# A change to a kernel

A Trainium2 kernel in raw Bass for eight cores. Each change is traced through the code before it is run; then its result is given, and at the end why.

## The inputs

From the reference program:

~~~python
D_MODEL = 1024
BATCH = 16
SEQ = 4096
DEPTH = 2
MOBA_HEADS = 8
MOBA_HEAD_DIM = D_MODEL // 16
MOBA_WIDTH = MOBA_HEADS * MOBA_HEAD_DIM
MOBA_BLOCK = 256
MOBA_TOP_BLOCKS = 3
MOBA_QUERY_BLOCK = 128
ROPE_THETA = 500000.0
ROPE_DIM = MOBA_HEAD_DIM // 4
GLA_HEADS = 4
GLA_KEY_DIM = D_MODEL // 8
GLA_VAL_DIM = D_MODEL // 8
GLA_K_WIDTH = GLA_HEADS * GLA_KEY_DIM
GLA_V_WIDTH = GLA_HEADS * GLA_VAL_DIM
GLA_GATE_RANK = 16
GLA_GATE_TAU = 16.0
GLA_CHUNK = 64
N_BRANCHES = 2
IN_SPLITS = (MOBA_WIDTH, MOBA_WIDTH, MOBA_WIDTH, GLA_K_WIDTH, GLA_K_WIDTH, GLA_V_WIDTH, GLA_V_WIDTH, GLA_GATE_RANK, D_MODEL, D_MODEL)
IN_COLS = 3 * MOBA_WIDTH + 2 * GLA_K_WIDTH + 2 * GLA_V_WIDTH + GLA_GATE_RANK + N_BRANCHES * D_MODEL
FFN_DIM = 7 * D_MODEL // 2
N_EXPERTS = 8
TOP_K = 2
EXPERT_DIM = 7 * D_MODEL // 2
MOE_TOKEN_BLOCK = 1024
N_DENSE_LAYERS = (DEPTH + 1) // 2
N_MOE_LAYERS = DEPTH // 2
DEEPNORM_ALPHA = (2 * DEPTH) ** 0.25
DEEPNORM_BETA = (8 * DEPTH) ** -0.25
def setup_inputs(seed: int = 0) -> dict:
    key = jax.random.key(seed)
    ks = jax.random.split(key, 20)
    def nrm(k, shape, scale):
        return jax.random.normal(k, shape, jnp.float32) * scale
    return {
        "x": nrm(ks[0], (BATCH, SEQ, D_MODEL), 1.0),
        "w_in": nrm(ks[1], (DEPTH, D_MODEL, IN_COLS), D_MODEL ** -0.5),
        "w_gla_gate_up": nrm(ks[2], (DEPTH, GLA_GATE_RANK, GLA_K_WIDTH), GLA_GATE_RANK ** -0.5),
        "b_gla_gate": nrm(ks[3], (DEPTH, GLA_K_WIDTH), 0.1),
        "gla_norm_g": 1.0 + nrm(ks[4], (DEPTH, GLA_V_WIDTH), 0.02),
        "w_branch_a": nrm(ks[5], (DEPTH, MOBA_WIDTH, D_MODEL), MOBA_WIDTH ** -0.5 * DEEPNORM_BETA),
        "w_branch_b": nrm(ks[6], (DEPTH, GLA_V_WIDTH, D_MODEL), GLA_V_WIDTH ** -0.5 * DEEPNORM_BETA),
        "w_out": nrm(ks[7], (DEPTH, D_MODEL, D_MODEL), D_MODEL ** -0.5 * DEEPNORM_BETA),
        "ln_mix_g": 1.0 + nrm(ks[8], (DEPTH, D_MODEL), 0.02),
        "ln_mix_b": nrm(ks[9], (DEPTH, D_MODEL), 0.02),
        "ffn_w_gate": nrm(ks[10], (N_DENSE_LAYERS, D_MODEL, FFN_DIM), D_MODEL ** -0.5),
        "ffn_w_up": nrm(ks[11], (N_DENSE_LAYERS, D_MODEL, FFN_DIM), D_MODEL ** -0.5),
        "ffn_w_down": nrm(ks[12], (N_DENSE_LAYERS, FFN_DIM, D_MODEL), FFN_DIM ** -0.5 * DEEPNORM_BETA),
        "moe_w_router": nrm(ks[13], (N_MOE_LAYERS, D_MODEL, N_EXPERTS), D_MODEL ** -0.5),
        "moe_w_gate": nrm(ks[14], (N_MOE_LAYERS, N_EXPERTS, D_MODEL, EXPERT_DIM), D_MODEL ** -0.5),
        "moe_w_up": nrm(ks[15], (N_MOE_LAYERS, N_EXPERTS, D_MODEL, EXPERT_DIM), D_MODEL ** -0.5),
        "moe_w_down": nrm(ks[16], (N_MOE_LAYERS, N_EXPERTS, EXPERT_DIM, D_MODEL), EXPERT_DIM ** -0.5 * DEEPNORM_BETA),
        "ln_ffn_g": 1.0 + nrm(ks[17], (DEPTH, D_MODEL), 0.02),
        "ln_ffn_b": nrm(ks[18], (DEPTH, D_MODEL), 0.02),
    }
~~~

## The kernel

This version passes the check below. Parts that the changes do not touch are left out, as marked.

~~~python
import math
from contextlib import ExitStack
import numpy as np
import concourse.bass as bass
import concourse.mybir as mybir
from concourse.bass_utils import run_bass_kernel_spmd
F32 = mybir.dt.float32
BF16 = mybir.dt.bfloat16
I32 = mybir.dt.int32
AF = mybir.ActivationFunctionType
ALU = mybir.AluOpType
AX = mybir.AxisListType
D = 1024
DEPTH = 2
MH, MD = 8, 64
MBLK = 256
GH, GK = 4, 128
FF = 3584
NE = 8
# ... lines 20 to 22 left out
G = 512
NEG = -240000.0
# ... lines 25 to 55 left out
class Sched:
# ... lines 57 to 59 left out
        self.ops = {e: [] for e in ENGS}
        self.nsem = 0
        self.all_res = []
        self.live_streams = []
        self.free_streams = {"pool": [], "sp": []}
    def res(self, name):
        r = Res(name)
        self.all_res.append(r)
        return r
    def _newsem(self, name):
        self.nsem += 1
        return self.stack.enter_context(self.nc.semaphore(f"{name[:40]}_{self.nsem}"))
# ... lines 72 to 99 left out
    def op(self, eng, fn, reads=(), writes=()):
# ... lines 101 to 105 left out
        st = Stream(name)
        st.sem = self._newsem(name[:48])
        return st
    def dma(self, q, out, in_, reads=(), writes=(), sres=None, load=True, stream=None, fn=None):
        o = Op(q, fn if fn is not None else (lambda e: e.dma_start(out=out, in_=in_)))
        o.is_dma = True
        st = stream if stream is not None else (sres.stream_w if load else sres.stream_r)
        if stream is None and (st is None or st.count >= DMA_EPOCH or st.q != q):
            fl = self.free_streams[q]
            while fl and fl[-1].count >= DMA_EPOCH - 64:
                fl.pop()
            if fl:
                st = fl.pop()
            else:
                st = Stream(sres.name + ("_w" if load else "_r"))
                st.sem = self._newsem(st.name[:48])
                st.q = q
            self.live_streams.append(st)
            if load:
                sres.stream_w = st
            else:
                sres.stream_r = st
        st.count += 1
        o.stream = st
        o.dval = st.count * 16
        self._collect(o, reads, writes)
# ... lines 132 to 138 stand in the diff
            self.op(e, lambda e_: e_.drain(), reads=(), writes=allr)
        for r in allr:
            r.stream_w = None
            r.stream_r = None
        for st in self.live_streams:
            self.free_streams[st.q].append(st)
        self.live_streams = []
    def emit(self, final_tokens=()):
        nc = self.nc
        esems = {}
        for e in ENGS:
            cnt = 0
            ep = 0
            for o in self.ops[e]:
# ... lines 153 to 160 left out
                if (e, ep) not in esems:
                    esems[(e, ep)] = self._newsem(f"s_{e}_{ep}")
# ... lines 163 to 202 left out
def block_table():
    tab = {}
    n = 0
    def add(key):
        nonlocal n
        tab[key] = n
        n += 1
    for l in range(DEPTH):
        for name, _ in INP:
# ... lines 212 to 232 left out
    def __init__(self, S=4096, NSEQ=2, layers=(0, 1), do_mix=True, do_ffn=True, dbg=False, parts="AB", skip=()):
        self.S = S
        self.NSEQ = NSEQ
        self.T = S * NSEQ
        self.layers = layers
        self.do_mix = do_mix
        self.do_ffn = do_ffn
        self.dbg = dbg
        self.parts = parts
        self.sparse = True
        self.skip = set(skip)
def build_program(cfg):
    S_, NSEQ, T = cfg.S, cfg.NSEQ, cfg.T
    NG = S_ // G
    NTS = S_ // 128
    NBK = S_ // MBLK
    nc = bass.Bass("TRN2", target_bir_lowering=False)
    def din(name, shape, dt=F32):
        return nc.dram_tensor(name, list(shape), dt, kind="ExternalInput").ap()
# ... lines 252 to 294 left out
    wsc_d = nc.dram_tensor("wsc", [BASE_M, 128, 4096], BF16, kind="Internal").ap()
# ... lines 296 to 299 left out
    wsc = _W()
    x1s = nc.dram_tensor("x1s", [T, D], F32, kind="Internal").ap()
    xs1 = nc.dram_tensor("xs1", [T, D], F32, kind="Internal").ap()
    yas = nc.dram_tensor("yas", [T // G, 128, 4, G], BF16, kind="Internal").ap()
    xts = nc.dram_tensor("xts", [T // G, 128, 8, G], BF16, kind="Internal").ap()
# ... lines 305 to 307 left out
    if cfg.dbg:
        NGT = T // G
        for nm, shp in (("ya", [NGT, 128, 4, 512]), ("ybT", [NGT, 128, 4, G]), ("yaT", [NGT, 128, 4, G]), ("QT", [NGT, 128, MH, G]),
                        ("mT", [NGT, 128, 8, G]), ("BT", [NGT, 16, MH, G])):
            dbg_t[nm] = nc.dram_tensor("dbg_" + nm, shp, BF16, kind="ExternalOutput").ap()
    with ExitStack() as top:
        S = Sched(nc, top)
        r_wsc = [S.res(f"wsc{i}") for i in range(NBLKS)]
        r_x1s = [S.res(f"x1s{i}") for i in range(T // G)]
        r_xs1 = [S.res(f"xs1{i}") for i in range(T // G)]
        r_yas = [S.res(f"yas{i}") for i in range(T // G)]
# ... lines 319 to 329 stand in the diff
            b = tab[key]
            if view == "c8":
                dst = wsc[b].rearrange("p (c n) -> p c n", c=8)
                s = src.rearrange("(c p) n -> p c n", p=128)
            elif view == "c4":
                dst = wsc[b].rearrange("p (c n) -> p c n", c=4)
                s = src.rearrange("(c p) n -> p c n", p=128)
            elif view == "d":
                for half in range(2):
                    dst = wsc[b][:, half * 2048:(half + 1) * 2048].rearrange("p (c n) -> p c n", c=4)
                    s = src[:, half * 512:(half + 1) * 512].rearrange("(c p) n -> p c n", p=128)
                    pre["ops"].append(S.dma("pool", dst, s, writes=[r_wsc[b]] if half else [], sres=r_wsc[b], load=True, stream=pre["st"]))
                return
            elif view == "lg":
                dst = wsc[b][:, 0:128].rearrange("p (c n) -> p c n", c=8)
                s = src.rearrange("(c p) n -> p c n", p=128)
            pre["ops"].append(S.dma("pool", dst, s, writes=[r_wsc[b]], sres=r_wsc[b], load=True, stream=pre["st"]))
        def prepass_layer(l):
# ... lines 348 to 374 stand in the diff
            return st.enter_context(nc.sbuf_tensor(f"{name}_{sbn['n']}", list(shape), dt))
        psb = [top.enter_context(nc.psum_tensor(f"ps{i}", [128, 512], F32)) for i in range(8)]
        r_ps = [S.res(f"ps{i}") for i in range(8)]
        identb = sb(top, "identb", [128, 128], BF16)
        r_ident = S.res("ident")
        S.dma("pool", identb[:], c_ident, writes=[r_ident], sres=r_ident)
        lgR = sb(top, "lgR", [128, T // 128, NE], F32)
# ... lines 382 to 408 left out
        def MM(out, lhsT, rhs, start, stop, R, W, **kw):
            S.op("pe", lambda e: e.matmul(out, lhsT=lhsT, rhs=rhs, start=start, stop=stop, **kw), reads=R, writes=W)
        def TR(out, in_, ident, R, W):
            S.op("pe", lambda e: e.transpose(out=out, in_=in_, identity=ident), reads=R, writes=W)
        def ACT(out, in_, func, R, W, **kw):
            S.op("act", lambda e: e.activation(out=out, in_=in_, func=func, **kw), reads=R, writes=W)
        def V(eng, meth, R, W, **kw):
            S.op(eng, lambda e: getattr(e, meth)(**kw), reads=R, writes=W)
# ... lines 417 to 434 left out
            ACT(stt[:, ks, 14], stt[:, ks, 14], AF.Sqrt, [r_st], [r_st])
        def ln_coef(stt, r_st, ks):
            V("dve", "reciprocal", [r_st], [r_st], out=stt[:, ks, 14], in_=stt[:, ks, 14])
            V("dve", "scalar_tensor_tensor", [r_st], [r_st], out=stt[:, ks, 15], in0=stt[:, ks, 12], scalar=-1.0, in1=stt[:, ks, 14],
              op0=ALU.mult, op1=ALU.mult)
        def ln_apply(x, r_x, stt, r_st, k, gb, bb, r_gb, out, r_out):
# ... lines 441 to 448 stand in the diff
            def cload(st, name, shape, dt, src, q="pool"):
                t = sb(st, name, shape, dt)
                r = S.res(name)
                S.dma(q, t[:], src, reads=[r_ident], writes=[r], sres=r)
                return t, r
            with ExitStack() as st:
              if "A" in cfg.parts:
                  wqkv = []
                  for name in ("qm", "km", "vm"):
                      off = dict(INP)[name]
                      wqkv.append(cload(st, "w_" + name, [128, 8, 512], BF16, w_in[l][:, off:off + 512].rearrange("(c p) n -> p c n", p=128)))
                  cc, r_cc = cload(st, "cc", [128, NTS, 16], F32, c_cc.rearrange("(t p) k -> p t k", p=128), q="sp")
                  ss, r_ss = cload(st, "ss", [128, NTS, 16], F32, c_ss.rearrange("(t p) k -> p t k", p=128), q="sp")
                  cmb, r_cmb = cload(st, "cmb", [128, 128], BF16, c_cmb[0][:, 0:128])
                  onesb = sb(st, "onesb", [128, 1], BF16)
                  r_ones = S.res("onesb")
                  V("pool", "memset", [], [r_ones], ap=onesb[:], constant=1.0)
                  KT = sb(st, "KT", [80, MH, S_], BF16)
                  r_KT = [S.res(f"KT{g}") for g in range(NG)]
# ... lines 468 to 470 left out
                  for h in range(1, MH):
                      rr = S.res(f"oh{h}")
                      S.dma("sp", KT[64:80, h, :], KT[64:80, 0, :], reads=[r_oh], writes=[rr], sres=rr)
                      r_ohc.append(rr)
                  VA = sb(st, "VA", [128, NTS, 4, 192], BF16)
                  r_VA = [S.res(f"VA{g}") for g in range(NG)]
                  for g in range(NG):
                      V("pool", "memset", [], [r_VA[g]], ap=VA[:, g * 4:(g + 1) * 4, :, 64:128], constant=1.0)
                  kmT = sb(st, "kmT", [80, MH, 16], BF16)
                  r_kmT = S.res("kmT")
                  xf = [sb(st, f"xf{i}", [128, D], F32) for i in range(2)]
                  r_xf = [S.res(f"xf{i}") for i in range(2)]
                  xb = [sb(st, f"xb{i}", [128, D], BF16) for i in range(2)]
# ... lines 484 to 493 stand in the diff
                  for i in range(2):
                      V("dve", "memset", [], r_QTs[i] + r_BTs[i], ap=QTs[i][64:80, :, :], constant=0.0)
                  gsb = sb(st, "gsb", [128, 3, 128], F32)
# ... lines 497 to 504 stand in the diff
                  r_rp = S.res("rp")
# ... lines 506 to 593 stand in the diff
                          for h in range(MH):
                              MM(pg[:, h * 16:(h + 1) * 16], QTb[:, h, t * 128:(t + 1) * 128], kmT[:, h, :], True, True,
                                 [r_QTb[t], r_BTb[t], r_kmT], [r_ps[pgi]])
                          g0 = gsb[:, 0, :]
                          g1 = gsb[:, 1, :]
                          e1 = gsb[:, 2, :]
                          V("dve", "tensor_tensor", [r_ps[pgi], r_pmt], [r_gsb], out=g0, in0=pg, in1=pmt[:, bb_, 0, :], op=ALU.mult)
                          V("dve", "tensor_tensor", [r_gsb, r_pmt], [r_gsb], out=g0, in0=g0, in1=pmt[:, bb_, 1, :], op=ALU.add)
                          g03 = g0.rearrange("p (h j) -> p h j", h=MH)
                          g13 = g1.rearrange("p (h j) -> p h j", h=MH)
                          e13 = e1.rearrange("p (h j) -> p h j", h=MH)
                          src3 = g03
                          for k in range(3):
                              V("dve", "tensor_reduce", [r_gsb], [r_gm], out=gm[:, k, :], in_=src3, axis=AX.X, op=ALU.max)
                              if k == 2:
                                  break
                              mb = gm[:, k, :].unsqueeze(2).broadcast_to([128, MH, 16])
                              V("dve", "tensor_tensor", [r_gsb, r_gm], [r_gsb], out=e13, in0=src3, in1=mb, op=ALU.is_ge)
                              V("dve", "scalar_tensor_tensor", [r_gsb], [r_gsb], out=g13, in0=e13, scalar=-BIG, in1=src3,
                                op0=ALU.mult, op1=ALU.add)
                              src3 = g13
                          mb = gm[:, 2, :].unsqueeze(2).broadcast_to([128, MH, 16])
# ... lines 616 to 636 stand in the diff
                          n = G - q0
                          si = PST[ring["st"] % len(PST)]
                          ring["st"] += 1
                          MM(psb[si][:, 0:n], KT[:, h, c * 128:(c + 1) * 128], QTb[:, h, q0:G], True, gk != g,
                             [r_KT[gk], r_oh] + r_ohc + r_QB, [r_ps[si]])
                          if gk == g:
                              MM(psb[si][:, 0:128], identb[:], cmb[:], False, True, [r_ident, r_cmb], [r_ps[si]])
                          pi = ring["pt"] % NPT
                          ring["pt"] += 1
                          ACT(PT[pi][:, 0:n], psb[si][:, 0:n], AF.Exp, [r_ps[si]], [r_PT[pi]], scale=1.0 / 8.0)
                          slots[(h, c)] = (pi, q0, n)
                      def emit_pv(h, c):
                          gk = c // 4
                          hh, pr = h % 2, h // 2
                          PACC = PACCS[hh]
                          acc = psb[PACC]
                          pi, q0, n = slots.pop((h, c))
                          MM(acc[:, q0:G], VA[:, c, pr, hh * 64:hh * 64 + 128], PT[pi][:, 0:n], c == 0, c == nch - 1,
# ... lines 655 to 663 stand in the diff
                          if pre is not None:
# ... lines 665 to 690 stand in the diff
                  set_ring(st, 6)
                  uu, r_uu = cload(st, "uu_B", [128, 128], F32, c_u)
                  tri, r_tri = cload(st, "tri_B", [128, 128], F32, c_tri)
                  lnm_g, r_lng = cload(st, "lnm_g_B", [128, D], F32, ln_mg[l].partition_broadcast(128))
                  lnm_b, r_lnb = cload(st, "lnm_b_B", [128, D], F32, ln_mb[l].partition_broadcast(128))
                  gnt, r_gnt = cload(st, "gnt_B", [128, 512], F32, gn_g[l].partition_broadcast(128))
                  wupa = sb(st, "wupa_B", [32, 512], BF16)
                  r_wupa = S.res("wupa")
                  V("pool", "memset", [], [r_wupa], ap=wupa[:], constant=0.0)
# ... lines 700 to 708 left out
                  xT = sb(st, "xT_B", [128, 8, G], BF16)
                  r_xT = S.res("xT")
                  yaT = sb(st, "yaTb_B", [128, 4, G], BF16)
                  r_yaT = S.res("yaTb")
# ... lines 713 to 755 left out
                  ring = {"big": 0, "x": 0, "ln": 0}
                  pbigB = [0, 1, 2, 4, 5]
                  def nbig():
                      i = pbigB[ring["big"] % len(pbigB)]
                      ring["big"] += 1
                      return i
                  for s in range(NSEQ):
                      V("pool", "memset", [], [r_stf[0]], ap=stf[:], constant=0.0)
                      V("pool", "memset", [], [r_stb[0]], ap=stb[:], constant=0.0)
                      for g in range(NG):
                          tok0 = s * S_ + g * G
# ... lines 767 to 770 left out
                          def proj_tm(key, consume):
                              wv, rw = wload((l, key), "c8")
# ... lines 773 to 778 left out
                          wv, rw = wload((l, "lg"), "lg")
# ... lines 780 to 870 left out
                          for half in range(2):
                              ga_v, rga = wload((l, f"ga{half}"), "c8")
                              gb_v, rgb = wload((l, f"gb{half}"), "c8")
                              for mm_ in range(4):
# ... lines 875 to 884 left out
                                  V("dve", "tensor_tensor", [r_ps[pi], r_sg[0]], [r_sg[0]], out=sg[:, 0, :], in0=psb[pi][:], in1=sg[:, 0, :], op=ALU.mult)
                                  pi = nbig()
                                  for c in range(8):
                                      MM(psb[pi][:], gb_v[:, c, cs], xT[:, c, :], c == 0, c == 7, [r_xT, rgb], [r_ps[pi]])
                                  ACT(sg[:, 1, :], psb[pi][:], AF.Sigmoid, [r_ps[pi]], [r_sg[1]])
                                  pi = nbig()
                                  for c in range(4):
                                      MM(psb[pi][:], wb_v[:, c, ms], ybT[:, c, :], c == 0, c == 3, [r_ybT, rwb], [r_ps[pi]])
                                  V("dve", "tensor_tensor", [r_ps[pi], r_sg[1]], [r_sg[1]], out=sg[:, 1, :], in0=psb[pi][:], in1=sg[:, 1, :], op=ALU.mult)
                                  V("dve", "tensor_tensor", [r_sg[0], r_sg[1]], [r_mT], out=mT[:, m, :], in0=sg[:, 0, :], in1=sg[:, 1, :], op=ALU.add)
# ... lines 895 to 900 stand in the diff
                              i = ring["ln"] % 2
                              ring["ln"] += 1
                              r0 = tok0 + t * 128
                              S.dma("pool", tin[i][:], x_src[r0:r0 + 128, :], reads=[r_xsrc[gi]], writes=[r_tin[i]], sres=r_tin[i])
                              for half, (wv_, rw_) in enumerate(((wo_v0, rwo0), (wo_v1, rwo1))):
                                  pi = nbig()
                                  for c in range(8):
                                      MM(psb[pi][:], mT[:, c, t * 128:(t + 1) * 128], wv_[:, c, :], c == 0, c == 7, [r_mT, rw_], [r_ps[pi]])
# ... lines 909 to 918 left out
        def phase_ffn(l, dst, r_dst, is_final):
            NGRPS = T // G
            with ExitStack() as st:
# ... lines 922 to 927 left out
                xf = [[sb(st, f"fxf{i}_{t}", [128, D], F32) for t in range(4)] for i in range(2)]
                r_xf = [[S.res(f"fxf{i}_{t}") for t in range(4)] for i in range(2)]
                xb = [sb(st, f"fxb{i}", [128, D], BF16) for i in range(2)]
                r_xb = [S.res(f"fxb{i}") for i in range(2)]
                xT = [sb(st, f"fxT{i}", [128, 8, G], BF16) for i in range(2)]
# ... lines 933 to 941 left out
                ring = {"big": 0, "sg": 0, "yo": 0}
                PTR = 7
                def nbig():
                    i = ring["big"] % 7
                    ring["big"] += 1
                    return i
                def load_x(gi):
                    for t in range(4):
                        r0 = gi * G + t * 128
                        S.dma("sp", xf[gi % 2][t][:], x1s[r0:r0 + 128, :], reads=[r_x1s[gi]], writes=[r_xf[gi % 2][t]], sres=r_xf[gi % 2][t])
                def cast_x(gi, t):
                    V("pool", "tensor_copy", [r_xf[gi % 2][t]], [r_xb[t % 2]], out=xb[t % 2][:], in_=xf[gi % 2][t][:])
                def trans_x(gi, t):
                    ptr = psb[PTR][:].bitcast(BF16).rearrange("p (c n) -> p c n", c=8)
                    for c in range(8):
                        TR(ptr[:, c, :], xb[t % 2][:, c * 128:(c + 1) * 128], identb[:], [r_xb[t % 2], r_ident], [r_ps[PTR]])
                    V("dve", "tensor_copy", [r_ps[PTR]], [r_xT[gi % 2][t]], out=xT[gi % 2][:, :, t * 128:(t + 1) * 128], in_=ptr)
# ... lines 959 to 964 left out
                def norm(gi):
# ... lines 966 to 968 left out
                    for t in range(4):
                        i = ring["yo"] % 2
                        ring["yo"] += 1
                        r0 = gi * G + t * 128
# ... lines 973 to 1028 left out
        def phase_moe(l, dst, r_dst, is_final):
# ... lines 1030 to 1036 left out
            with ExitStack() as so:
# ... lines 1038 to 1045 left out
                with ExitStack() as st:
                    R = S.res("route")
# ... lines 1048 to 1080 left out
                    L = lgR[:]
# ... lines 1082 to 1202 left out
                with ExitStack() as st:
# ... lines 1204 to 1216 left out
                    def nbig():
                        i = ring["big"] % 7
                        ring["big"] += 1
                        return i
# ... lines 1221 to 1241 left out
                    def trans_x(n, q):
                        ptr = psb[PTR][:].bitcast(BF16).rearrange("p (c n) -> p c n", c=8)
                        for c in range(8):
                            TR(ptr[:, c, :], xg[n % 2][q][:, c * 128:(c + 1) * 128], identb[:], [r_xg[n % 2][q], r_ident], [r_ps[PTR]])
                        V("dve", "tensor_copy", [r_ps[PTR]], [r_xT[n % 2][q]], out=xT[n % 2][:, :, q * 128:(q + 1) * 128], in_=ptr)
# ... lines 1247 to 1292 left out
                with ExitStack() as st:
# ... lines 1294 to 1298 left out
                    NBUF = 6
                    y0, y1, tin, yo = ([sb(st, f"{nm}{i}", [128, D], F32) for i in range(NBUF)] for nm in ("oy0_", "oy1_", "otin", "oyo"))
# ... lines 1301 to 1313 left out
                    for i in range(NT + 1):
# ... lines 1315 to 1321 left out
                        if i > 0:
# ... lines 1323 to 1325 left out
                            r0 = (i - 1) * 128
                            o = S.dma("sp", dst[r0:r0 + 128, :], yo[b][:], reads=[r_yo[b]], writes=[r_dst[r0 // G]], sres=r_yo[b], load=False)
                            if is_final:
                                final_tokens.append(o)
                        if i + PRE < NT:
                            fetch(i + PRE)
# ... lines 1332 to 1355 stand in the diff
                          sres=r_x1s[gi])
            if not cfg.do_ffn:
                for gi in range(T // G):
                    o = S.dma("pool", y_out[gi * G:(gi + 1) * G, :], x1s[gi * G:(gi + 1) * G, :], reads=[r_x1s[gi]], writes=[r_yout[gi]],
# ... lines 1360 to 1365 stand in the diff
                else:
                    ph(l, xs1, r_xs1, False)
        stats = S.emit(final_tokens)
        print("instr/wait per engine:", stats, "sems:", S.nsem, flush=True)
    return nc
def host_consts(S_):
# ... lines 1372 to 1384 left out
    blk = np.arange(16)[:, None]
# ... lines 1386 to 1403 left out
def kernel(**inputs):
    ncores = 8
    S_ = 4096
# ... lines 1407 to 1421 left out
    res = run_bass_kernel_spmd(nc, in_maps, core_ids=list(range(ncores)))
    out = np.concatenate([np.asarray(r["y"]).reshape(nseq, S_, D) for r in res.results], axis=0)
    return out.astype(np.float32)
~~~

## The check

Each version is built for the chip and then run in the instruction-level simulator with its race detector on. The run must end, and the outputs must be finite and agree with the reference within bounds. A version can fail by a data race, a semaphore race, a deadlock, NaN or inf, wrong values, a read of memory that it has not written, or a refusal by the build. The simulator fills memory that was never written with NaN and refuses most reads of bytes that still belong to an earlier tile. The race detector takes semaphore waits and drains, with what follows from them, as order. Queue order serves between TensorE's matmuls and transposes, except in the row-tile case below; on another engine it does not order a compute instruction's write after an earlier compute instruction's read, whatever the distance. It also counts as data races, when nothing orders them, two engines on one PSUM bank and 32-partition quadrant, reads included; two matmuls from different row tiles of one tiling mode into one bank and quadrant; and two Pool instructions in which different Q7 cores both read or both write the same 16 partitions, the cores being counted from each operand's start partition. A wait on an engine's compute instruction covers its earlier compute instructions. Most reads of SBUF or PSUM bytes last written under another tensor's name are refused, padding included.

## Change 1, to the kernel above

~~~diff
--- before.py
+++ after.py
@@ -132,7 +132,7 @@
         self.ops[q].append(o)
         return o
     def barrier(self):
-        allr = list(self.all_res)
+        allr = [r for r in self.all_res if not r.name.startswith("wsc")]
         for e in ENGS:
             if e == "sp":
                 continue
@@ -319,11 +319,13 @@
         r_xts = [S.res(f"xts{i}") for i in range(T // G)]
         final_tokens = []
         r_dbg = S.res("dbg")
-        pre = {"st": None, "ops": []}
+        pre = {"st": None, "ops": [], "name": None, "done": set()}
         def pre_begin(name):
             pre["st"] = S.new_stream(name)
             pre["ops"] = []
+            pre["name"] = name
         def pre_end():
+            pre["done"].add(pre["name"])
             for o in pre["ops"]:
                 o.dval = pre["st"].count * 16
         def conv(key, src, view):
@@ -348,27 +350,40 @@
             pre_begin(f"pre_l{l}")
             for name, off in INP[3:]:
                 conv((l, name), w_in[l][:, off:off + 512], "c8")
+                yield
             conv((l, "lg"), w_in[l][:, LG_OFF:LG_OFF + 16], "lg")
             conv((l, "wa"), w_ba[l], "c4")
+            yield
             conv((l, "wb"), w_bb[l], "c4")
+            yield
             conv((l, "wo0"), w_o[l][:, 0:512], "c8")
+            yield
             conv((l, "wo1"), w_o[l][:, 512:1024], "c8")
             pre_end()
+            yield
         def prepass_ffn():
             pre_begin("pre_ffn")
             for i in range(7):
                 conv(("f", "g", i), f_g[0][:, i * 512:(i + 1) * 512], "c8")
+                yield
                 conv(("f", "u", i), f_u[0][:, i * 512:(i + 1) * 512], "c8")
+                yield
                 conv(("f", "d", i), f_d[0][i * 512:(i + 1) * 512, :], "d")
-            pre_end()
+                if i == 6:
+                    pre_end()
+                yield
         def prepass_moe(experts=range(NE)):
             for e in experts:
                 pre_begin(f"pre_moe{e}")
                 for i in range(7):
                     conv(("m", e, "g", i), m_g[0][e][:, i * 512:(i + 1) * 512], "c8")
+                    yield
                     conv(("m", e, "u", i), m_u[0][e][:, i * 512:(i + 1) * 512], "c8")
+                    yield
                     conv(("m", e, "d", i), m_d[0][e][i * 512:(i + 1) * 512, :], "d")
-                pre_end()
+                    if i == 6:
+                        pre_end()
+                    yield
         sbn = {"n": 0}
         def sb(st, name, shape, dt):
             sbn["n"] += 1
@@ -441,8 +456,7 @@
             ACT(x[:], x[:], AF.Identity, [r_x, r_st], [r_x], scale=stt[:, k, 14:15], bias=stt[:, k, 15:16])
             V("pool", "tensor_tensor", [r_x] + r_gb, [r_x], out=x[:], in0=x[:], in1=gb[:], op=ALU.mult)
             V("pool", "tensor_tensor", [r_x] + r_gb, [r_out], out=out, in0=x[:], in1=bb[:], op=ALU.add)
-        def phase_mixer(l, x_src, r_xsrc, hooks=(), router=False):
-            hooks = list(hooks)
+        def phase_mixer(l, x_src, r_xsrc, router=False):
             pbig = [0, 1]
             pst = [3, 4]
             PACCS, PTR, PMISC = (2, 5), 6, 7
@@ -484,10 +498,12 @@
                   r_xb = [S.res(f"xb{i}") for i in range(2)]
                   xT = sb(st, "xT", [128, 8, G], BF16)
                   r_xTt = [S.res(f"xT{t}") for t in range(4)]
-                  QA = sb(st, "QA", [128, 4, 512], BF16)
-                  r_QA = [S.res(f"QA{t}") for t in range(4)]
+                  QA = sb(st, "QA", [128, 2, 512], BF16)
+                  r_QA = [[S.res(f"QA{t}{k}") for k in "rc"] for t in range(2)]
                   KA = sb(st, "KA", [128, 4, 512], BF16)
-                  r_KA = [S.res(f"KA{t}") for t in range(4)]
+                  r_KA = [[S.res(f"KA{t}{k}") for k in "rc"] for t in range(4)]
+                  VS = sb(st, "VS", [128, 4, 512], BF16)
+                  r_VS = [S.res(f"VS{t}") for t in range(4)]
                   QTs = [sb(st, f"QT{i}", [80, MH, G], BF16) for i in range(2)]
                   r_QTs = [[S.res(f"QT{i}_{t}") for t in range(4)] for i in range(2)]
                   r_BTs = [[S.res(f"BT{i}_{t}") for t in range(4)] for i in range(2)]
@@ -497,8 +513,8 @@
                   r_gsb = S.res("gsb")
                   gm = sb(st, "gm", [128, 3, 8], F32)
                   r_gm = S.res("gm")
-                  bias_tm = sb(st, "bias_tm", [128, 128], BF16)
-                  r_btm = S.res("bias_tm")
+                  bias_tm = sb(st, "bias_tm", [128, 2, 128], BF16)
+                  r_btm = [S.res("bias_tm0"), S.res("bias_tm1")]
                   pmt = sb(st, "pmt", [128, 2, 3, 128], F32)
                   r_pmt = S.res("pmt")
                   rp = sb(st, "rp", [128, 2, 8, 16], F32)
@@ -506,88 +522,89 @@
                   NPT = 4
                   PT = [sb(st, f"PT{i}", [128, G], BF16) for i in range(NPT)]
                   r_PT = [S.res(f"PT{i}") for i in range(NPT)]
-                  rcp = sb(st, "rcp", [128, G], F32)
-                  r_rcp = [S.res("rcp0"), S.res("rcp1")]
-                  yaT = [sb(st, f"yaT{i}", [128, 4, G], BF16) for i in range(2)]
-                  r_yaT = [[S.res(f"yaT{i}_{h}") for h in range(MH)] for i in range(2)]
-                  ring = {"big": 0, "st": 0, "pt": 0, "x": 0}
-                  PST, PACCS, PBIG, PTR = (0, 1, 2), (3, 4), (5, 6), 7
+                  den = sb(st, "den", [128, G], F32)
+                  yraw = sb(st, "yraw", [128, G], F32)
+                  r_den = [S.res("den0"), S.res("den1")]
+                  r_yraw = [S.res("yraw0"), S.res("yraw1")]
+                  yaT = sb(st, "yaT", [128, 4, G], BF16)
+                  r_yaT = S.res("yaT")
+                  ring = {"big": 0, "st": 0, "pt": 0}
+                  PST, PACCS, PBIG = (0, 1, 2), (3, 4), (5, 6, 7)
+                  NTL = T // 128
                   def nbig():
                       i = PBIG[ring["big"] % len(PBIG)]
                       ring["big"] += 1
                       return i
-                  NSTEP = 28
-                  def prelude(s, g):
+                  NSTEP = 50
+                  def load_x(n):
+                      if n < NTL:
+                          S.dma("sp", xf[n % 2][:], x_src[n * 128:(n + 1) * 128, :], reads=[r_xsrc[n // 4]], writes=[r_xf[n % 2]], sres=r_xf[n % 2])
+                  def cast_x(n):
+                      if n < NTL:
+                          i = n % 2
+                          V("pool", "tensor_copy", [r_xf[i]], [r_xb[i]], out=xb[i][:], in_=xf[i][:])
+                          load_x(n + 2)
+                  def trans_x(n):
+                      i, t = n % 2, n % 4
+                      pi = nbig()
+                      pv = psb[pi][:].bitcast(BF16).rearrange("p (c n) -> p c n", c=8)
+                      for c in range(8):
+                          TR(pv[:, c, :], xb[i][:, c * 128:(c + 1) * 128], identb[:], [r_xb[i], r_ident], [r_ps[pi]])
+                      V("dve", "tensor_copy", [r_ps[pi]], [r_xTt[t]], out=xT[:, :, t * 128:(t + 1) * 128], in_=pv)
+                      cast_x(n + 1)
+                  def proj(wi, t, consume):
+                      wv, rw = wqkv[wi]
+                      pi = nbig()
+                      for c in range(8):
+                          MM(psb[pi][:], xT[:, c, t * 128:(t + 1) * 128], wv[:, c, :], c == 0, c == 7, [r_xTt[t], rw], [r_ps[pi]])
+                          if c == 3:
+                              yield
+                      consume(psb[pi], r_ps[pi])
+                      yield
+                  def rope(ps, rps, tt, dst, r_dst):
+                      p3 = ps[:].rearrange("p (h d) -> p h d", h=MH)
+                      d3 = dst.rearrange("p (h d) -> p h d", h=MH)
+                      ccb = cc[:, tt, :].unsqueeze(1).broadcast_to([128, MH, 16])
+                      ssb = ss[:, tt, :].unsqueeze(1).broadcast_to([128, MH, 16])
+                      ACT(d3[:, :, 16:64], p3[:, :, 16:64], AF.Copy, [rps], [r_dst[1], rps])
+                      V("dve", "tensor_tensor", [rps, r_cc], [r_rp], out=rp[:, 0, :, :], in0=p3[:, :, 0:16], in1=ccb, op=ALU.mult)
+                      V("dve", "tensor_tensor", [rps, r_ss], [r_rp], out=rp[:, 1, :, 0:8], in0=p3[:, :, 8:16], in1=ssb[:, :, 0:8], op=ALU.mult)
+                      V("dve", "tensor_tensor", [rps, r_ss], [r_rp], out=rp[:, 1, :, 8:16], in0=p3[:, :, 0:8], in1=ssb[:, :, 8:16], op=ALU.mult)
+                      V("dve", "tensor_tensor", [r_rp], [r_dst[0]], out=d3[:, :, 0:16], in0=rp[:, 0, :, :], in1=rp[:, 1, :, :], op=ALU.add)
+                  def split_heads(src, r_src, dst, wres):
+                      pi = nbig()
+                      pv = psb[pi][:].bitcast(BF16).rearrange("p (c n) -> p c n", c=8)
+                      for pr in range(4):
+                          TR(pv[:, pr, :], src[:, pr * 128:(pr + 1) * 128], identb[:], r_src + [r_ident], [r_ps[pi]])
+                      for hh in range(2):
+                          V("dve", "tensor_copy", [r_ps[pi]], [wres], out=dst[:, hh::2, :], in_=pv[hh * 64:(hh + 1) * 64, 0:4, :])
+                  def split_K(g, t):
+                      tt = g * 4 + t
+                      split_heads(KA[:, t, :], r_KA[t], KT[0:64, :, tt * 128:(tt + 1) * 128], r_KT[g])
+                  def v_view(g, t):
+                      return VA[:, g * 4 + t, :, :].rearrange("p a (k d) -> p a k d", k=3)[:, :, 0:3:2, :]
+                  def prelude(s, g, staged):
                       QTb, r_QTb, r_BTb = QTs[g % 2], r_QTs[g % 2], r_BTs[g % 2]
                       tok0 = s * S_ + g * G
                       gi = tok0 // G
-                      ptr8 = psb[PTR][:].bitcast(BF16).rearrange("p (c n) -> p c n", c=8)
+                      n0 = tok0 // 128
+                      if g == 0:
+                          V("dve", "memset", [], [r_kmT], ap=kmT[:], constant=0.0)
                       for bb_ in range(2):
                           blk = g * 2 + bb_
                           S.dma("sp", pmt[:, bb_, 0, :], c_pm[blk].partition_broadcast(128), reads=[r_ident], writes=[r_pmt], sres=r_pmt)
                           S.dma("sp", pmt[:, bb_, 1, :], c_pa[blk].partition_broadcast(128), reads=[r_ident], writes=[r_pmt], sres=r_pmt)
                           S.dma("sp", pmt[:, bb_, 2, :], c_own[blk].partition_broadcast(128), reads=[r_ident], writes=[r_pmt], sres=r_pmt)
-                      xi = []
-                      for t in range(4):
-                          i = ring["x"] % 2
-                          ring["x"] += 1
-                          xi.append(i)
-                          r0 = tok0 + t * 128
-                          S.dma("sp", xf[i][:], x_src[r0:r0 + 128, :], reads=[r_xsrc[gi]], writes=[r_xf[i]], sres=r_xf[i])
-                          V("pool", "tensor_copy", [r_xf[i]], [r_xb[i]], out=xb[i][:], in_=xf[i][:])
-                          for c in range(8):
-                              TR(ptr8[:, c, :], xb[i][:, c * 128:(c + 1) * 128], identb[:], [r_xb[i], r_ident], [r_ps[PTR]])
-                          V("dve", "tensor_copy", [r_ps[PTR]], [r_xTt[t]], out=xT[:, :, t * 128:(t + 1) * 128], in_=ptr8)
-                          yield
-                      S.dma("sp", xts[gi], xT[:], reads=r_xTt, writes=[r_xts[gi]], sres=r_xTt[0], load=False)
-                      def rope_to(dst, r_dst):
-                          def consume(t, ps, rps):
-                              tt = g * 4 + t
-                              p3 = ps[:].rearrange("p (h d) -> p h d", h=MH)
-                              d3 = dst[:, t, :].rearrange("p (h d) -> p h d", h=MH)
-                              ccb = cc[:, tt, :].unsqueeze(1).broadcast_to([128, MH, 16])
-                              ssb = ss[:, tt, :].unsqueeze(1).broadcast_to([128, MH, 16])
-                              V("dve", "tensor_tensor", [rps, r_cc], [r_rp], out=rp[:, 0, :, :], in0=p3[:, :, 0:16], in1=ccb, op=ALU.mult)
-                              V("dve", "tensor_tensor", [rps, r_ss], [r_rp], out=rp[:, 1, :, 0:8], in0=p3[:, :, 8:16], in1=ssb[:, :, 0:8], op=ALU.mult)
-                              V("dve", "tensor_tensor", [rps, r_ss], [r_rp], out=rp[:, 1, :, 8:16], in0=p3[:, :, 0:8], in1=ssb[:, :, 8:16], op=ALU.mult)
-                              V("dve", "tensor_tensor", [r_rp], [r_dst[t]], out=d3[:, :, 0:16], in0=rp[:, 0, :, :], in1=rp[:, 1, :, :], op=ALU.add)
-                              ACT(d3[:, :, 16:64], p3[:, :, 16:64], AF.Copy, [rps], [r_dst[t]])
-                          return consume
-                      def cons_v(t, ps, rps):
-                          tt = g * 4 + t
-                          ov = VA[:, tt, :, :].rearrange("p a (k d) -> p a k d", k=3)[:, :, 0:3:2, :]
-                          ACT(ov, ps[:].rearrange("p (a k d) -> p a k d", a=4, k=2), AF.Copy, [rps], [r_VA[g]])
-                      for (wv, rw), consume in zip(wqkv, (rope_to(QA, r_QA), rope_to(KA, r_KA), cons_v)):
-                          for t in range(4):
-                              pi = nbig()
-                              for c in range(8):
-                                  MM(psb[pi][:], xT[:, c, t * 128:(t + 1) * 128], wv[:, c, :], c == 0, c == 7,
-                                     [r_xTt[t], rw], [r_ps[pi]])
-                              consume(t, psb[pi], r_ps[pi])
-                              yield
-                      def split_heads(src, r_src, t, dst, wres):
+                      def kmean(b):
+                          pk = nbig()
                           for pr in range(4):
-                              TR(ptr8[:, pr, :], src[:, t, pr * 128:(pr + 1) * 128], identb[:], [r_src, r_ident], [r_ps[PTR]])
+                              for k2 in range(2):
+                                  MM(psb[pk][:, pr:pr + 1], KA[:, 2 * b + k2, pr * 128:(pr + 1) * 128], onesb[:, 0:1], k2 == 0, k2 == 1,
+                                     r_KA[2 * b + k2] + [r_ones], [r_ps[pk]])
                           for hh in range(2):
-                              V("dve", "tensor_copy", [r_ps[PTR]], [wres], out=dst[:, hh::2, :], in_=ptr8[hh * 64:(hh + 1) * 64, 0:4, :])
-                      for t in range(4):
-                          tt = g * 4 + t
-                          split_heads(KA, r_KA[t], t, KT[0:64, :, tt * 128:(tt + 1) * 128], r_KT[g])
-                          if t % 2 == 1:
-                              pk = nbig()
-                              for pr in range(4):
-                                  for k2 in range(2):
-                                      MM(psb[pk][:, pr:pr + 1], KA[:, t - 1 + k2, pr * 128:(pr + 1) * 128], onesb[:, 0:1], k2 == 0, k2 == 1,
-                                         [r_KA[t - 1 + k2], r_ones], [r_ps[pk]])
-                              blk = g * 2 + t // 2
-                              for hh in range(2):
-                                  V("dve", "tensor_scalar_mul", [r_ps[pk]], [r_kmT], out=kmT[0:64, hh::2, blk],
-                                    in0=psb[pk][hh * 64:(hh + 1) * 64, 0:4], scalar1=1.0 / MBLK)
-                          yield
-                      for t in range(4):
-                          split_heads(QA, r_QA[t], t, QTb[0:64, :, t * 128:(t + 1) * 128], r_QTb[t])
-                          yield
-                      for t in range(4):
+                              V("dve", "tensor_scalar_mul", [r_ps[pk]], [r_kmT], out=kmT[0:64, hh::2, g * 2 + b],
+                                in0=psb[pk][hh * 64:(hh + 1) * 64, 0:4], scalar1=1.0 / MBLK)
+                      def gate(t):
                           bb_ = t // 2
                           pgi = nbig()
                           pg = psb[pgi][:, 0:128]
@@ -616,21 +633,65 @@
                           V("dve", "tensor_tensor", [r_gsb, r_gm], [r_gsb], out=e13, in0=g03, in1=mb, op=ALU.is_ge)
                           V("dve", "tensor_tensor", [r_gsb, r_pmt], [r_gsb], out=e1, in0=e1, in1=pmt[:, bb_, 0, :], op=ALU.mult)
                           V("dve", "tensor_tensor", [r_gsb, r_pmt], [r_gsb], out=e1, in0=e1, in1=pmt[:, bb_, 2, :], op=ALU.add)
-                          V("dve", "tensor_scalar", [r_gsb], [r_btm], out=bias_tm[:], in0=e1, scalar1=-1.0, scalar2=-NEG,
+                          V("dve", "tensor_scalar", [r_gsb], [r_btm[t % 2]], out=bias_tm[:, t % 2, :], in0=e1, scalar1=-1.0, scalar2=-NEG,
                             op0=ALU.add, op1=ALU.mult)
-                          pb = psb[PTR][:].bitcast(BF16)[0:16, :].rearrange("p (h n) -> p h n", h=MH)
+                      def bias_T(t):
+                          pi = nbig()
+                          pb = psb[pi][:].bitcast(BF16)[0:16, :].rearrange("p (h n) -> p h n", h=MH)
                           for h in range(MH):
-                              TR(pb[:, h, :], bias_tm[:, h * 16:(h + 1) * 16], identb[:], [r_btm, r_ident], [r_ps[PTR]])
-                          V("dve", "tensor_copy", [r_ps[PTR]], [r_BTb[t]], out=QTb[64:80, :, t * 128:(t + 1) * 128], in_=pb)
-                          yield
+                              TR(pb[:, h, :], bias_tm[:, t % 2, h * 16:(h + 1) * 16], identb[:], [r_btm[t % 2], r_ident], [r_ps[pi]])
+                          V("dve", "tensor_copy", [r_ps[pi]], [r_BTb[t]], out=QTb[64:80, :, t * 128:(t + 1) * 128], in_=pb)
+                      trans_x(n0)
+                      yield
+                      for t in range(4 + 2):
+                          if t < 3:
+                              trans_x(n0 + t + 1)
+                              if t == 2:
+                                  S.dma("sp", xts[gi], xT[:], reads=r_xTt, writes=[r_xts[gi]], sres=r_xTt[0], load=False)
+                              yield
+                          if t < 4:
+                              tt = g * 4 + t
+                              yield from proj(0, t, lambda ps, rps: rope(ps, rps, tt, QA[:, t % 2, :], r_QA[t % 2]))
+                              if t > 0:
+                                  split_heads(QA[:, (t - 1) % 2, :], r_QA[(t - 1) % 2], QTb[0:64, :, (t - 1) * 128:t * 128], r_QTb[t - 1])
+                                  yield
+                              yield from proj(1, t, lambda ps, rps: rope(ps, rps, tt, KA[:, t, :], r_KA[t]))
+                              if t > 0 and not staged:
+                                  split_K(g, t - 1)
+                                  yield
+                              if staged:
+                                  yield from proj(2, t, lambda ps, rps: ACT(VS[:, t, :], ps[:], AF.Copy, [rps], [r_VS[t]]))
+                              else:
+                                  yield from proj(2, t, lambda ps, rps: ACT(v_view(g, t), ps[:].rearrange("p (a k d) -> p a k d", a=4, k=2),
+                                                                            AF.Copy, [rps], [r_VA[g]]))
+                          elif t == 4:
+                              split_heads(QA[:, 1, :], r_QA[1], QTb[0:64, :, 384:512], r_QTb[3])
+                              yield
+                              if not staged:
+                                  split_K(g, 3)
+                                  yield
+                          if t in (2, 4):
+                              kmean(t // 2 - 1)
+                              yield
+                          if 1 <= t <= 4:
+                              gate(t - 1)
+                              yield
+                          if t >= 2:
+                              bias_T(t - 2)
+                              yield
+                  def finish_staged(g):
+                      for t in range(4):
+                          split_K(g, t)
+                          V("pool", "tensor_copy", [r_VS[t]], [r_VA[g]], out=v_view(g, t),
+                            in_=VS[:, t, :].rearrange("p (a k d) -> p a k d", a=4, k=2))
                   def attend(s, g, pre):
                       QTb, r_QB = QTs[g % 2], r_QTs[g % 2] + r_BTs[g % 2]
                       gi = (s * S_ + g * G) // G
-                      yi = gi % 2
                       nch = 4 * (g + 1)
                       items = [(h, c) for h in range(MH) for c in range(nch)]
                       PIPE = 2
                       slots = {}
+                      post = []
                       def emit_st(h, c):
                           gk = c // 4
                           q0 = (c % 4) * 128 if gk == g else 0
@@ -655,9 +716,14 @@
                              [r_PT[pi], r_VA[gk]], [r_ps[PACC]], skip_group_check=True)
                           if c == nch - 1:
                               y0, d0 = hh * 64, 64 - hh * 64
-                              V("dve", "reciprocal", [r_ps[PACC]], [r_rcp[hh]], out=rcp[y0:y0 + 64, :], in_=acc[d0:d0 + 64, :])
-                              V("dve", "tensor_tensor", [r_ps[PACC], r_rcp[hh]], [r_yaT[yi][h]], out=yaT[yi][y0:y0 + 64, pr, :],
-                                in0=acc[y0:y0 + 64, :], in1=rcp[y0:y0 + 64, :], op=ALU.mult)
+                              V("dve", "tensor_copy", [r_ps[PACC]], [r_den[hh]], out=den[y0:y0 + 64, :], in_=acc[d0:d0 + 64, :])
+                              V("dve", "tensor_copy", [r_ps[PACC]], [r_yraw[hh]], out=yraw[y0:y0 + 64, :], in_=acc[y0:y0 + 64, :])
+                              if hh == 1:
+                                  for q in range(2):
+                                      post.append(lambda q=q: V("dve", "reciprocal", r_den, r_den, out=den[:, q * 256:(q + 1) * 256],
+                                                                in_=den[:, q * 256:(q + 1) * 256]))
+                                  post.append(lambda pr=pr: V("pool", "tensor_tensor", r_den + r_yraw, [r_yaT], out=yaT[:, pr, :],
+                                                              in0=yraw[:], in1=den[:], op=ALU.mult))
                       total = len(items) + PIPE
                       done = 0
                       for idx in range(total):
@@ -665,26 +731,38 @@
                               while done * total < NSTEP * idx:
                                   next(pre, None)
                                   done += 1
+                          if idx % 20 == 19:
+                              next(convs, None)
                           if idx < len(items):
                               emit_st(*items[idx])
+                          if post:
+                              post.pop(0)()
                           if idx >= PIPE:
                               emit_pv(*items[idx - PIPE])
-                      S.dma("sp", yas[gi], yaT[yi][:], reads=r_yaT[yi], writes=[r_yas[gi]], sres=r_yaT[yi][0], load=False)
-                      if hooks:
-                          hooks.pop(0)()
+                      while post:
+                          post.pop(0)()
+                      S.dma("sp", yas[gi], yaT[:], reads=[r_yaT], writes=[r_yas[gi]], sres=r_yaT, load=False)
                       if pre is not None:
                           for _ in pre:
                               pass
+                  load_x(0)
+                  load_x(1)
+                  cast_x(0)
+                  for _ in prelude(0, 0, False):
+                      pass
                   for s in range(NSEQ):
-                      V("dve", "memset", [], [r_kmT], ap=kmT[:], constant=0.0)
-                      for _ in prelude(s, 0):
-                          pass
-                      if s == 0 and l == cfg.layers[0]:
-                          prepass_layer(l)
                       for g in range(NG):
-                          attend(s, g, prelude(s, g + 1) if g + 1 < NG else None)
-            while hooks:
-                hooks.pop(0)()
+                          if g + 1 < NG:
+                              attend(s, g, prelude(s, g + 1, False))
+                          elif s + 1 < NSEQ:
+                              attend(s, g, prelude(s + 1, 0, True))
+                              finish_staged(0)
+                          else:
+                              attend(s, g, None)
+            convs_until(f"pre_l{l}")
+            if l == cfg.layers[-1]:
+                for _ in convs:
+                    pass
             S.barrier()
             with ExitStack() as st:
               if "B" in cfg.parts:
@@ -895,6 +973,9 @@
                           if cfg.dbg:
                               final_tokens.append(S.dma("pool", dbg_t["ybT"][gi], ybT[:], reads=[r_ybT], writes=[r_dbg], sres=r_dbg))
                               final_tokens.append(S.dma("pool", dbg_t["mT"][gi], mT[:], reads=[r_mT], writes=[r_dbg], sres=r_dbg))
+                          if l != cfg.layers[-1]:
+                              for _ in range(3):
+                                  next(convs, None)
                           wo_v0, rwo0 = wload((l, "wo0"), "c8")
                           wo_v1, rwo1 = wload((l, "wo1"), "c8")
                           for t in range(4):
@@ -1332,24 +1413,27 @@
             S.barrier()
         r_xin = [S.res(f"xin{i}") for i in range(T // G)]
         r_yout = [S.res(f"yout{i}") for i in range(T // G)]
-        pend = []
-        for n_, l in enumerate(cfg.layers):
-            if not (n_ == 0 and cfg.do_mix):
-                pend.append(lambda l=l: prepass_layer(l))
-            if l % 2 == 0:
-                pend.append(prepass_ffn)
-            else:
-                for e in range(NE):
-                    pend.append(lambda e=e: prepass_moe([e]))
+        def all_convs():
+            for l in cfg.layers:
+                if cfg.do_mix and "B" in cfg.parts:
+                    yield from prepass_layer(l)
+                if l % 2 == 0:
+                    yield from prepass_ffn()
+            for l in cfg.layers:
+                if l % 2 == 1:
+                    yield from prepass_moe()
+        convs = all_convs()
+        def convs_until(name):
+            while name not in pre["done"] and next(convs, 0) != 0:
+                pass
         if not cfg.do_mix:
-            while pend:
-                pend.pop(0)()
+            for _ in convs:
+                pass
         last = cfg.layers[-1]
         for l in cfg.layers:
             src, rsrc = (x_in, r_xin) if l == cfg.layers[0] else (xs1, r_xs1)
             if cfg.do_mix:
-                hk, pend = pend, []
-                phase_mixer(l, src, rsrc, hooks=hk, router=(l % 2 == 1 and cfg.do_ffn and cfg.sparse))
+                phase_mixer(l, src, rsrc, router=(l % 2 == 1 and cfg.do_ffn and cfg.sparse))
             if (not cfg.do_mix) or ("B" not in cfg.parts):
                 for gi in range(T // G):
                     S.dma("pool", x1s[gi * G:(gi + 1) * G, :], src[gi * G:(gi + 1) * G, :], reads=[rsrc[gi]], writes=[r_x1s[gi]],
@@ -1360,6 +1444,8 @@
                               sres=r_yout[gi])
                     final_tokens.append(o)
             if cfg.do_ffn:
+                if l % 2 == 0:
+                    convs_until("pre_ffn")
                 ph = phase_moe if (l % 2 == 1 and cfg.sparse) else phase_ffn
                 if l == last:
                     ph(l, y_out, r_yout, True)
~~~

### Trace

1. Diff in order.
 - `barrier`: `allr` drops every res named `wsc*`.
 - `pre`: gains `name` and `done`. The three prepasses become generators.
 - `phase_mixer`: `hooks` goes.
 - Buffers: QA 4 to 2 slots, VS new, `bias_tm` doubled, `rcp` becomes `den` plus `yraw`, `yaT` 2 to 1, and `r_QA`/`r_KA` get pairs (rope, copy).
 - Banks: PBIG becomes (5, 6, 7), and the local `PTR = 7` goes.
 - `prelude`: software-pipelined, with a staged form for the next sequence.
 - `attend`: normalisation is deferred through `post`, and `next(convs, None)` comes every 20 trips.
 - Phase B: three conversions per group. Driver: `all_convs`, `convs_until`.

2. Is any converted block read before its stream total is set? `conv` records its DMAs with `stream=pre["st"]`, and `pre_end` rewrites `o.dval` to the total. A reader emitted before `pre_end` would be the risk. Phase B of layer l follows `convs_until(f"pre_l{l}")`, the FFN follows `convs_until("pre_ffn")`, and the last layer drains `convs` before phase B, hence before the MoE. In `next(convs, 0) != 0` a yield gives None, so the loop runs on until the name is in `done`. One generator means one open stream. For an expert the stream has 7·(1+1+2) = 28 DMAs, total 448, and a wait asks for the whole total. For `"d"` the first half has `writes=[]`, which the total still covers.

3. Does leaving wsc out of the barrier lose an order? The copies are DRAM to DRAM and each block is written once. Readers that name `r_wsc[b]` wait on it directly, and reads into SBUF belong to SBUF resources that the barrier keeps. These streams are never put in `live_streams`, because `stream` is given, so they are not recycled. How the MoE names its expert-weight reads is in lines left out. If it names none, the old barrier was its cover; nothing printed shows that.

4. xf/xb prefetch. `load_x(0)`, `load_x(1)`, `cast_x(0)` reads xf0 and then loads tile 2 into xf0. `trans_x(0)` reads xb0, then `cast_x(1)` fills xb1 and loads tile 3. Last: `trans_x(63)` calls `cast_x(64)`, which `n < NTL` stops. Tiles run on across sequences in the same order that the preludes take them. Every access carries `r_xf[i]` or `r_xb[i]`, and `r_xsrc[n // 4]` is the right group.

5. Prelude, by trip.
 - t=0: tile 1 transposed, Q0 into QA0, K0, V0.
 - t=1: Q1 into QA1, split Q0, gate(0).
 - t=2: Q2 into QA0, whose split has been issued; split Q1, kmean(0), gate(1), bias_T(0).
 - t=3: gate(2), bias_T(1).
 - t=4: split Q3 from QA1, kmean(1), gate(3), bias_T(2).
 - t=5: bias_T(3).
 `bias_tm` alternates: gate(t-1) and bias_T(t-2) take different slots. The lambdas over `t` and `tt` run inside their own `yield from`, before `t` changes.

6. gate(0) now runs before its own block's kmean. Does it need that mean? The selection is multiplied by `pmt[:, bb_, 0, :]`, then `pmt[:, bb_, 2, :]` is added and 1 subtracted. An own block also present in mask 0 could sum to 2 and give a positive bias, so mask 0 should hold past blocks only. `host_consts` is left out, but this reading fits the arithmetic. gate(2) and gate(3), whose past includes block 2g, come after kmean(0). The memset at `g == 0` keeps kmT finite, with rows 64:80 zero.

7. PSUM banks. PST 0–2 and PACCS 3, 4 belong to attend; 5–7 go only to the prelude. A projection that yields at c == 3 keeps its bank, as no other `nbig` falls between its halves. The PSUM page makes two engines reading one bank and quadrant a collision. In `rope` ACT and DVE both read it, but ACT lists `rps` as a write: `[r_dst[1], rps]`. The DVE reads then depend on ACT, so the pair is ordered. In `proj(2,...)` only ACT reads, elsewhere in the prelude only DVE.

8. The removed `PTR = 7`: `PTR` is a local of `phase_mixer`, so it stays 6 in phase B. Printed `pbigB = [0, 1, 2, 4, 5]` has no 6. Phase B's other bank uses are left out; accesses through `r_ps[PTR]` would stay tracked under the new index.

9. Staged prelude (1, 0) beside attend(0, 7). QTs[0] against QTs[1]: disjoint. KT and VA are untouched because `split_K` is skipped and V goes to VS. kmT is used only by gating, and attend(0, 7) does none. attend drains `pre`, then `finish_staged(0)` splits KA 0–3 and copies VS into VA group 0. The next prelude overwrites KA only afterwards. Shapes: VS as (128, 4, 2, 64) against `v_view` (128, 4, 2, 64). The ones at 64:128 stay. The Pool copy is SBUF to SBUF from partition 0, so each Q7 core keeps its own partitions.

10. Deferred normalisation. Even head: numerator rows 0–63, denominators 64–127, copied to `den[0:64]` and `yraw[0:64]`. Odd head: mirrored. Tightest case g = 0, nch = 4: pv(1, 3) falls at idx 9, the posts run at 10, 11 and 12, and pv(2, 3), which rewrites den, is at idx 13. At g = 7, nch = 32, the gap is wider. pv(7, 3) at idx 33 is flushed by `while post`. The multiply is on Pool with SBUF operands only, which is legal. Its reads `r_den + r_yraw` hold off later DVE writes. Single `yaT` is read by the store under `r_yaT`, so the next group's multiply waits.

11. Space in phase A, bytes per partition: wqkv 24576, cc/ss 4096, cmb 256, onesb 2, KT 65536, VA 49152, kmT 256, xf 8192, xb 4096, xT 8192, QA 2048, KA 4096, VS 4096, QTs 16384, gsb 1536, gm 96, bias_tm 512, pmt 3072, rp 1024, PT 4096, den and yraw 4096, yaT 4096. Sum 209506; with identb 256 and lgR 2048, 211810. The Trainium skill gives about 208 KiB usable, so about 1,000 are left for the globals in left-out lines. Growth: −2048 + 4096 + 256 + 2048 − 4096 = +256. The earlier version fitted, so only a slack under 256 bytes would refuse this one.

12. Deadlock: all dependencies are recorded in one program order, generators included; a wait on a conversion asks for its stream's total, but its readers come after `pre_end` and `barrier` leaves out the wsc resources, so waits point backwards only. DMAs on one stream: xf has one load in flight per slot, and xts repeats only after xT is rewritten, which waits for the previous store.

13. Weighing. No printed line shows a fault. The riskiest new access is the staged V copy into VA group 0 while attend(0, 7) has just read it; `[r_VS[t]], [r_VA[g]]` orders it after those reads. What remains is unseen: MoE weight reads without the barrier, bank 6 in phase B, and the thin SBUF margin. The forecast is a pass.

Verdict before the run: it passes the check (chance of passing: 79 in 100).

### Result

The version passed the check. It also gave the right result on a Trainium2 chip.

## Why change 1 passed

A near version failed with a data race:

~~~text
PsumBankConflict: PSUM bank conflict (core 0): DVE READ(ps7) and the earlier Activation READ(ps7) both use PSUM bank 7, partitions 0-31, and nothing orders them: the earlier instruction is Activation instruction #1 and engine DVE is only synchronized with Activation instructions through #0.
Prior Instruction I-88089 : ACT Activation out=[dt.bfloat16@QA_19_set+16:[[1024, 128], [64, 8], [1, 48]]] in=[dt.float32@ps7_set+16:[[512, 128], [64, 8], [1, 48]], 0, 1, 0] func=ActivationFunctionType.Copy  update:S[s_act_0_52]++1
[cut]
~~~

From that version to this one:

~~~diff
--- before.py
+++ after.py
@@ -567,5 +567,5 @@
                       ccb = cc[:, tt, :].unsqueeze(1).broadcast_to([128, MH, 16])
                       ssb = ss[:, tt, :].unsqueeze(1).broadcast_to([128, MH, 16])
-                      ACT(d3[:, :, 16:64], p3[:, :, 16:64], AF.Copy, [rps], [r_dst[1]])
+                      ACT(d3[:, :, 16:64], p3[:, :, 16:64], AF.Copy, [rps], [r_dst[1], rps])
                       V("dve", "tensor_tensor", [rps, r_cc], [r_rp], out=rp[:, 0, :, :], in0=p3[:, :, 0:16], in1=ccb, op=ALU.mult)
                       V("dve", "tensor_tensor", [rps, r_ss], [r_rp], out=rp[:, 1, :, 0:8], in0=p3[:, :, 8:16], in1=ssb[:, :, 0:8], op=ALU.mult)
~~~

The riskiest place is `rope`. The change moves the ACT copy ahead of the DVE reads of the same bank and splits `r_QA`/`r_KA` into "r" and "c" resources. In the kernel before, ACT came last and wrote `r_dst[t]`, the resource the final DVE add also wrote. That write-after-write put ACT behind the add, and so behind the earlier DVE reads.

With the split, ACT writes `r_dst[1]` and the add writes `r_dst[0]`, so that order is gone. Two reads of `rps` make no dependency by themselves. The near version had exactly `[rps], [r_dst[1]]`. Its message names DVE READ(ps7) against Activation READ(ps7), with DVE synchronized with Activation only "through #0". The Activation output lies in `QA_19`, which fits the Q call of `rope`; the DVE partner is likely the first `tensor_tensor`.

Listing `rps` among ACT's writes makes each DVE read of the bank a read after a write, so DVE waits for ACT. The deciding rule, that two engines may not be unordered on one bank and quadrant even when both read, is in the message and on the PSUM page. The page measured errors and wrong data for such reads on trn2. The near version on a chip: not run.

The trace in hindsight. The forecast was right. Step 7 decided it: it quoted `[r_dst[1], rps]` and showed that this orders ACT before the DVE reads, the pair the near version's message reports. No step's conclusion is found false, though step 7's "5–7 go only to the prelude" is too narrow: `finish_staged` also takes those banks, through `split_K`, after `attend` has drained the prelude.

Steps 3, 6, 8 and 11 rested partly on left-out lines: MoE weight reads, `host_consts`, bank 6 in phase B, the remaining SBUF globals. The pass settles, for this run, that the kernel fits, that gating before the own block's mean gives right values, and that no race was reported from the narrower barrier or bank 6. Step 13 called the staged V copy the riskiest access; the near version's failure lay in `rope`.

To carry over. When a change reorders two engines' reads of one PSUM bank, or splits a tracking resource that both wrote, check that some declared write still orders the two reads, since two declared reads give no order.
